# A change to a kernel

A Trainium2 kernel in Tile. Each change is traced through the code before it is run; then its result is given, and at the end why.

## The inputs

From the reference program:

~~~python
D_MODEL = 1024
BATCH = 1
SEQ = 256
DEPTH = 2
EPS = 1e-6
BLOCK = 128
MLA_HEADS = 8
MLA_Q_LORA = 256
MLA_KV_LORA = 128
MLA_NOPE = 64
MLA_ROPE = 32
MLA_V = 64
ROPE_BASE = 10000.0
DIL_HEADS = 8
DIL_HEAD_DIM = 64
DIL_PATTERNS = ((128, 1), (512, 4), (2048, 16))
SWA_Q_HEADS = 16
SWA_KV_HEADS = 2
SWA_HEAD_DIM = 64
SWA_WINDOW = 128
D_FF = -(-8 * D_MODEL // (3 * 256)) * 256
N_EVEN = (DEPTH + 1) // 2
N_ODD = DEPTH // 2
MIX_IN_A = MLA_Q_LORA + MLA_KV_LORA + MLA_ROPE
MIX_IN_B = 3 * DIL_HEADS * DIL_HEAD_DIM
MIX_IN = MIX_IN_A + MIX_IN_B
MIX_OUT = MLA_HEADS * MLA_V + DIL_HEADS * DIL_HEAD_DIM
MLA_QK = MLA_NOPE + MLA_ROPE
SWA_QKV = (SWA_Q_HEADS + 2 * SWA_KV_HEADS) * SWA_HEAD_DIM
SWA_OUT = SWA_Q_HEADS * SWA_HEAD_DIM
kernel_name = "hybrid_mla_dilated_swa_sink_trunk"
_drawn_inputs = setup_inputs
def setup_inputs(seed: int = 0) -> dict:
    key = jax.random.key(seed)
    ks = jax.random.split(key, 16)
    f32 = jnp.float32
    def w(k, shape, fan_in):
        return jax.random.normal(k, shape, f32) * (fan_in ** -0.5)
    def gain(k, shape):
        return 1.0 + 0.05 * jax.random.normal(k, shape, f32)
    return {
        "x": jax.random.normal(ks[0], (BATCH, SEQ, D_MODEL), f32),
        "attn_norm": gain(ks[1], (DEPTH, D_MODEL)),
        "ffn_norm": gain(ks[2], (DEPTH, D_MODEL)),
        "final_norm": gain(ks[3], (D_MODEL,)),
        "e_w_in": w(ks[4], (N_EVEN, D_MODEL, MIX_IN), D_MODEL),
        "e_q_norm": gain(ks[5], (N_EVEN, MLA_Q_LORA)),
        "e_kv_norm": gain(ks[6], (N_EVEN, MLA_KV_LORA)),
        "e_w_uq": w(ks[7], (N_EVEN, MLA_Q_LORA, MLA_HEADS * MLA_QK), MLA_Q_LORA),
        "e_w_ukv": w(ks[8], (N_EVEN, MLA_KV_LORA, MLA_HEADS * (MLA_NOPE + MLA_V)), MLA_KV_LORA),
        "e_w_out": w(ks[9], (N_EVEN, MIX_OUT, D_MODEL), MIX_OUT),
        "o_w_qkv": w(ks[10], (N_ODD, D_MODEL, SWA_QKV), D_MODEL),
        "o_sinks": jax.random.normal(ks[11], (N_ODD, SWA_Q_HEADS), f32),
        "o_w_out": w(ks[12], (N_ODD, SWA_OUT, D_MODEL), SWA_OUT),
        "f_w_gate_up": w(ks[13], (DEPTH, D_MODEL, 2 * D_FF), D_MODEL),
        "f_w_down": w(ks[14], (DEPTH, D_FF, D_MODEL), D_FF),
    }
def setup_inputs(seed=0):
    import zlib
    import numpy as np
    out = dict(_drawn_inputs(seed))
    spreads = {}
    factors = {'e_q_norm': 6.919, 'e_kv_norm': 4.24, 'ffn_norm': 2.78, 'o_sinks': 4.382}
    for name, (base, spread) in spreads.items():
        noise = np.random.default_rng([zlib.crc32(name.encode()), seed]).standard_normal(out[name].shape)
        drawn = base * np.exp(spread * noise) if base else spread * noise
        out[name] = __import__('jax').numpy.asarray(drawn.astype(out[name].dtype))
    for name, factor in factors.items():
        out[name] = (out[name] * factor).astype(out[name].dtype)
    return out
~~~

## The kernel

This version passes the check below.

~~~python
import math
from contextlib import ExitStack
import numpy as np
import concourse.bass as bass
import concourse.tile as tile
from concourse import mybir
from concourse._compat import with_exitstack
from concourse.masks import make_identity
F32 = mybir.dt.float32
F32R = mybir.dt.float32r
AF = mybir.ActivationFunctionType
ALU = mybir.AluOpType
P = 128
D = 1024
KT = D // P
S = 256
FF = 2816
NCH = FF // 256
EPS = 1e-6
WARM = 10
BIG = 3.0e38
MLA_SCALE = 1.0 / math.sqrt(96.0)
class Piece:
    def __init__(self, hi, lo, n):
        self.hi, self.lo, self.n = hi, lo, n
    def at(self, kt, a, b):
        return self.hi[:, kt * self.n + a : kt * self.n + b], self.lo[:, kt * self.n + a : kt * self.n + b]
@with_exitstack
def trunk(ctx: ExitStack, tc: tile.TileContext, dr):
    nc = tc.nc
    cpool = ctx.enter_context(tc.tile_pool(name="cpool", bufs=1))
    wpool = ctx.enter_context(tc.tile_pool(name="wpool", bufs=7))
    rpool = ctx.enter_context(tc.tile_pool(name="rpool", bufs=3))
    big = ctx.enter_context(tc.tile_pool(name="big", bufs=22))
    tpool = ctx.enter_context(tc.tile_pool(name="tpool", bufs=2))
    work = ctx.enter_context(tc.tile_pool(name="work", bufs=3))
    small = ctx.enter_context(tc.tile_pool(name="small", bufs=8))
    psum = ctx.enter_context(tc.tile_pool(name="psum", bufs=4, space=bass.MemoryType.PSUM))
    streams = {}
    def fetch(name, parts=1):
        src, n, kts = dr[name]
        u = streams.setdefault(name, [0, []])
        units, _, width = src.shape
        if u[0] >= units:
            return
        raw = rpool.tile([P, 2048], F32, tag="raw", name=f"raw_{name}_{u[0]}")
        per, cut = n * kts, width // parts
        for i in range(parts):
            nc.sync.dma_start(raw[:, i * cut : (i + 1) * cut], src[u[0]][:, i * cut : (i + 1) * cut])
        for i in range(width // per):
            hi = wpool.tile([P, 1024], F32R, tag="wh", name=f"wh_{name}_{u[0]}_{i}")
            lo = wpool.tile([P, 1024], F32R, tag="wl", name=f"wl_{name}_{u[0]}_{i}")
            step = min(per, cut)
            for a in range(0, per, step):
                part = raw[:, i * per + a : i * per + a + step]
                nc.scalar.copy(hi[:, a : a + step], part)
                nc.vector.tensor_sub(lo[:, a : a + step], part, hi[:, a : a + step].bitcast(F32))
            u[1].append(Piece(hi, lo, n))
        u[0] += 1
    def piece(name, i):
        while len(streams.get(name, [0, []])[1]) <= i:
            fetch(name)
        return streams[name][1][i]
    def mm3(out, act, w, first, last):
        (ah, al), (wh, wl) = act, w
        nc.tensor.matmul(out, ah, wh, start=first, stop=False)
        nc.tensor.matmul(out, ah, wl, start=False, stop=False)
        nc.tensor.matmul(out, al, wh, start=False, stop=last)
    def acc(name):
        return psum.tile([P, 512], F32, tag="acc", name=name)
    def att(tag, name):
        return psum.tile([P, 512], F32, tag=tag, bufs=1, name=name)
    turn = [0]
    def any_att(name):
        turn[0] += 1
        return att("tspo"[turn[0] % 4], name)
    def split(src, hi, lo):
        nc.scalar.copy(hi, src)
        nc.vector.tensor_sub(lo, src, hi.bitcast(F32))
    ident = cpool.tile([P, P], F32, tag="ident", name="ident")
    make_identity(nc, ident)
    mhalf = cpool.tile([P, 2], F32, tag="mhalf", name="mhalf")
    nc.gpsimd.memset(mhalf, -0.5)
    warm = cpool.tile([P, 512], mybir.dt.bfloat16, tag="warm", name="warm")
    nc.vector.memset(warm, 0.0)
    pw = acc("warm")
    for i in range(WARM):
        nc.tensor.matmul(pw, warm[:, :P], warm, start=i == 0, stop=i == WARM - 1)
    hT = [[[None] * KT for _ in range(2)] for _ in range(2)]
    def actT(b, kt):
        return hT[b][0][kt], hT[b][1][kt]
    g0 = cpool.tile([P, KT], F32, tag="g0", name="g0")
    nc.scalar.dma_start(g0, dr["g0T"])
    for q in range(4):
        fetch("c", 2 if q == 0 else 1)
        xq = big.tile([P, 512], F32, tag="big", name=f"xT{q}")
        nc.sync.dma_start(xq, dr["xT"][:, q * 512 : (q + 1) * 512])
        hi = tpool.tile([P, 512], F32R, tag="hTh", bufs=4, name=f"xTh{q}")
        lo = tpool.tile([P, 512], F32R, tag="hTl", bufs=4, name=f"xTl{q}")
        for j in range(2):
            kt = 2 * q + j
            sl = slice(j * S, (j + 1) * S)
            src = xq[:, sl]
            nc.scalar.activation(hi[:, sl], src, AF.Copy, scale=g0[:, kt : kt + 1])
            nc.vector.scalar_tensor_tensor(
                out=lo[:, sl], in0=src, scalar=g0[:, kt : kt + 1],
                in1=hi[:, sl].bitcast(F32), op0=ALU.mult, op1=ALU.subtract,
            )
            for b in range(2):
                hT[b][0][kt] = hi[:, j * S + b * P : j * S + (b + 1) * P]
                hT[b][1][kt] = lo[:, j * S + b * P : j * S + (b + 1) * P]
    pc = [acc(f"c{b}") for b in range(2)]
    for kt in range(KT):
        for b in range(2):
            mm3(pc[b][:, :416], actT(b, kt), piece("c", kt // 2).at(kt % 2, 0, 416), kt == 0, kt == KT - 1)
    fetch("b", 2)
    fetch("b", 2)
    h = [cpool.tile([P, D], F32, tag=f"h{b}", name=f"h{b}") for b in range(2)]
    for b in range(2):
        nc.sync.dma_start(h[b], dr["x"][b * P : (b + 1) * P, :])
    gqkv = cpool.tile([P, 384], F32, tag="gqkv", name="gqkv")
    nc.sync.dma_start(gqkv, dr["gqkv"])
    def rsqrt_eps(ms, name):
        w = ms.shape[1]
        r = small.tile([P, w], F32, tag="rstd", bufs=12, name=f"rstd_{name}")
        nc.vector.tensor_scalar_add(ms, ms, EPS)
        nc.gpsimd.tensor_tensor(out=r, in0=ms, in1=mhalf[:, :w], op=ALU.pow)
        return r
    def mean_squares(src, scale, dst, name):
        junk = work.tile([P, src.shape[1]], mybir.dt.bfloat16, tag="junk", bufs=1, name=f"junk_{name}")
        nc.scalar.activation(junk, src, AF.Square, scale=scale, accum_out=dst)
    def row_rstd(b, name):
        ms = small.tile([P, 1], F32, tag="ss", name=f"ss_{name}{b}")
        mean_squares(h[b], 1.0 / 32.0, ms, f"{name}{b}")
        return rsqrt_eps(ms, f"{name}{b}")
    rstd = [row_rstd(b, "n0") for b in range(2)]
    rope = cpool.tile([P, 2, 3, 64], F32, tag="rope", name="rope")
    mask = cpool.tile([P, S], F32, tag="mask", name="mask")
    fetch("uq")
    fetch("ukv")
    nc.sync.dma_start(rope, dr["rope"].rearrange("p (b t f) -> p b t f", b=2, t=3))
    nc.sync.dma_start(mask, dr["mask"])
    cT, kr = [], []
    for b in range(2):
        sc = small.tile([P, 2], F32, tag="sc", bufs=2, name=f"sc{b}")
        for j, n in enumerate((256, 128)):
            nc.vector.tensor_scalar_mul(sc[:, j : j + 1], rstd[b], 1.0 / math.sqrt(n))
        ms = small.tile([P, 2], F32, tag="ss2", name=f"ssc{b}")
        mean_squares(pc[b][:, 0:256], sc[:, 0:1], ms[:, 0:1], f"cq{b}")
        mean_squares(pc[b][:, 256:384], sc[:, 1:2], ms[:, 1:2], f"ckv{b}")
        r = rsqrt_eps(ms, f"c{b}")
        r2 = small.tile([P, 2], F32, tag="r2", bufs=2, name=f"r2{b}")
        nc.vector.tensor_scalar_mul(r2, r, rstd[b])
        cg = big.tile([P, 512], F32, tag="big", name=f"cg{b}")
        for j, (a, e) in enumerate(((0, 256), (256, 384))):
            nc.vector.scalar_tensor_tensor(
                out=cg[:, a:e], in0=pc[b][:, a:e], scalar=r2[:, j : j + 1], in1=gqkv[:, a:e],
                op0=ALU.mult, op1=ALU.mult,
            )
        c = small.tile([P, 32], F32, tag="krn", bufs=2, name=f"krn{b}")
        nc.scalar.activation(c, pc[b][:, 384:416], AF.Copy, scale=rstd[b])
        pt = any_att(f"cT{b}")
        for j in range(3):
            nc.tensor.transpose(pt[:, j * P : (j + 1) * P], cg[:, j * P : (j + 1) * P], ident)
        hi = big.tile([P, 512], F32R, tag="big", name=f"cTh{b}")
        lo = big.tile([P, 512], F32R, tag="big", name=f"cTl{b}")
        split(pt[:, :384], hi[:, :384], lo[:, :384])
        cT.append((hi, lo))
        krb = small.tile([P, 32], F32, tag="kr", bufs=2, name=f"kr{b}")
        t = [small.tile([P, 16], F32, tag="krt", bufs=4, name=f"krt{b}{i}") for i in range(2)]
        cos, nsin, sin = (rope[:, b, i, 0:16] for i in range(3))
        x1, x2 = c[:, 0:16], c[:, 16:32]
        nc.gpsimd.tensor_mul(krb[:, 0:16], x1, cos)
        nc.gpsimd.tensor_mul(krb[:, 16:32], x2, cos)
        nc.gpsimd.tensor_mul(t[0], x2, nsin)
        nc.gpsimd.tensor_mul(t[1], x1, sin)
        nc.gpsimd.tensor_add(krb[:, 0:16], krb[:, 0:16], t[0])
        nc.gpsimd.tensor_add(krb[:, 16:32], krb[:, 16:32], t[1])
        kr.append(krb)
    def ckt(b, kt):
        return cT[b][0][:, kt * P : (kt + 1) * P], cT[b][1][:, kt * P : (kt + 1) * P]
    def project(wname, base, per, groups, out, scale, name):
        jobs = []
        for j in groups:
            hold = {}
            def job(j, q, b, hold):
                if q == 0 and b == 0:
                    hold["p"] = [acc(f"{name}{j}{i}") for i in range(2)]
                for i in range(per):
                    kt = per * q + i
                    mm3(hold["p"][b], actT(b, kt), piece(wname, base(j) + q).at(i, 0, 512), kt == 0, kt == KT - 1)
                if q == KT // per - 1:
                    t = big.tile([P, 512], F32, tag="big", name=f"{name}s{j}{b}")
                    nc.scalar.activation(t, hold["p"][b], AF.Copy, scale=scale[b])
                    out[j][b] = t
            for q in range(KT // per):
                for b in range(2):
                    jobs.append(lambda j=j, q=q, b=b, hold=hold: job(j, q, b, hold))
        return jobs
    qkvB = [[None, None] for _ in range(3)]
    bjobs = project("b", lambda j: 4 * j, 2, range(3), qkvB, rstd, "b")
    for f in bjobs[:8]:
        f()
    qA = [[None, None], [None, None]]
    kA = [[None, None], [None, None]]
    vA = [None, None]
    for b in range(2):
        for half in range(2):
            pq = acc(f"pq{b}{half}")
            for kt in range(2):
                mm3(pq[:, :384], ckt(b, kt), piece("uq", kt).at(0, half * 384, (half + 1) * 384), kt == 0, kt == 1)
            t = big.tile([P, 512], F32, tag="big", name=f"qA{b}{half}")
            qA[b][half] = t[:, :384].rearrange("p (h f) -> p h f", f=96)
            nc.scalar.copy(t[:, :384], pq[:, :384])
            r = qA[b][half]
            x1, x2 = r[:, :, 64:80], r[:, :, 80:96]
            cos, nsin, sin = (rope[:, b, i, :].rearrange("p (h f) -> p h f", f=16) for i in range(3))
            tt = [work.tile([P, 4, 16], F32, tag="ropet", bufs=4, name=f"ropet{b}{half}{i}") for i in range(2)]
            nc.gpsimd.tensor_mul(tt[0], x2, nsin)
            nc.gpsimd.tensor_mul(tt[1], x1, sin)
            nc.gpsimd.tensor_mul(x1, x1, cos)
            nc.gpsimd.tensor_mul(x2, x2, cos)
            nc.gpsimd.tensor_add(x1, x1, tt[0])
            nc.gpsimd.tensor_add(x2, x2, tt[1])
        pk = acc(f"pk{b}")
        mm3(pk, ckt(b, 2), piece("ukv", 0).at(0, 0, 512), True, True)
        for half in range(2):
            t = big.tile([P, 512], F32, tag="big", name=f"kA{b}{half}")
            kA[b][half] = t[:, :384].rearrange("p (h f) -> p h f", f=96)
            nc.scalar.copy(
                kA[b][half][:, :, 0:64],
                pk[:, half * 256 : (half + 1) * 256].rearrange("p (h f) -> p h f", f=64),
            )
            nc.gpsimd.tensor_copy(kA[b][half][:, :, 64:96], kr[b].unsqueeze(1).to_broadcast([P, 4, 32]))
        pv = acc(f"pv{b}")
        mm3(pv, ckt(b, 2), piece("ukv", 0).at(0, 512, 1024), True, True)
        vA[b] = big.tile([P, 512], F32, tag="big", name=f"vA{b}")
        nc.scalar.copy(vA[b], pv)
    class Head:
        def __init__(self, name, rows, turnq, v, bias, scale, sink):
            self.name, self.rows, self.turnq, self.v = name, rows, turnq, v
            self.bias, self.scale, self.sink = bias, scale, sink
        def scores(self):
            qk, r, name = self.turnq["qk"], self.rows, self.name
            qT, kT = qk[r, 0:256], qk[r, 256:512]
            ps = att("s", f"s_{name}")
            nc.tensor.matmul(ps[:, 0:128], qT[:, 0:128], kT[:, 0:128], start=True, stop=True)
            nc.tensor.matmul(ps[:, 128:384], qT[:, 128:256], kT, start=True, stop=True)
            sn = work.tile([P, 386], F32, tag="sn", bufs=3, name=f"sn_{name}")
            e = work.tile([P, 386], F32, tag="e", bufs=4, name=f"e_{name}")
            nm = small.tile([P, 2], F32, tag="nm", name=f"nm_{name}")
            sm = small.tile([P, 2], F32, tag="sm", name=f"sm_{name}")
            rs = small.tile([P, 2], F32, tag="rs", name=f"rs_{name}")
            bias, sink = self.bias(), self.sink
            w = 0
            if sink is not None:
                nc.gpsimd.tensor_copy(sn[:, 128:130], sink.to_broadcast([P, 2]))
                w = 1
            for b, (pa, pe, a, ba) in enumerate(((0, 128, 0, 128), (128, 384, 130, 0))):
                nc.vector.tensor_tensor_reduce(
                    out=sn[:, a : a + pe - pa], in0=ps[:, pa:pe], in1=bias[:, ba:256], op0=ALU.add, op1=ALU.min,
                    scale=-self.scale, scalar=BIG if sink is None else sink, accum_out=nm[:, b : b + 1],
                )
                x, y = ((0, 128 + w), (130 - w, 386))[b]
                nc.scalar.activation(
                    e[:, x:y], sn[:, x:y], AF.Exp, bias=nm[:, b : b + 1], scale=-1.0, accum_out=sm[:, b : b + 1]
                )
            nc.vector.reciprocal(rs, sm)
            for b, (x, y) in enumerate(((0, 128), (130, 386))):
                nc.gpsimd.tensor_scalar(
                    out=e[:, x:y], in0=e[:, x:y], scalar1=rs[:, b : b + 1], scalar2=1.0, op0=ALU.mult, op1=ALU.mult
                )
            self.e = e
        def turn_p(self):
            pp = att("p", f"pT_{self.name}")
            for j, a in enumerate((0, 130, 258)):
                nc.tensor.transpose(pp[:, j * P : (j + 1) * P], self.e[:, a : a + P], ident)
            self.pT = work.tile([P, 384], F32, tag="pT", bufs=3, name=f"pTs_{self.name}")
            nc.scalar.copy(self.pT[:, 0:192], pp[:, 0:192])
            nc.vector.tensor_copy(self.pT[:, 192:384], pp[:, 192:384])
        def values(self, po, row):
            o, pT = po[row : row + 64, 0:256], self.pT
            nc.tensor.matmul(o, self.v(0), pT[:, 0:256], start=True, stop=False)
            nc.tensor.matmul(o[:, 128:256], self.v(1), pT[:, 256:384], start=False, stop=True)
    oT = [None] * 8
    def oact(b, kt):
        return oT[kt][:, b * P : (b + 1) * P], oT[kt][:, 256 + b * P : 256 + (b + 1) * P]
    def turn_qk(parts, d, store, name):
        pt = att("t", f"qkT_{name}")
        for j, t in enumerate(parts()):
            nc.tensor.transpose(pt[:d, j * P : (j + 1) * P], t, ident)
        qk = work.tile([P, 512], F32, tag="qk", bufs=3, name=f"qk_{name}")
        nc.vector.tensor_copy(qk[:d, 0:256], pt[:d, 0:256])
        nc.scalar.copy(qk[:d, 256:512], pt[:d, 256:512])
        store["qk"] = qk
    def attention(turns, heads, kt0, fill):
        n = len(heads)
        total = len(fill)
        def run(share):
            want = total - int(round(total * min(1.0, share)))
            while len(fill) > want:
                fill.pop(0)()
        def turn_of(i):
            if i < n and turns[i] is not None:
                turns[i]()
        po, step = None, 1.0 / (n + 2)
        def finish(i):
            nonlocal po
            if not 0 <= i < n:
                return
            if i % 2 == 0:
                po = att("o", f"o_{heads[i].name}")
            heads[i].values(po, 64 * (i % 2))
            if i % 2 == 1:
                o = big.tile([P, 512], F32R, tag="big", name=f"oT_{heads[i].name}")
                split(po[:, 0:256], o[:, 0:256], o[:, 256:512])
                oT[kt0 + i // 2] = o
        turn_of(0)
        turn_of(1)
        for i in range(-2, n + 1):
            t = (i + 2) * step
            if i + 2 < n:
                heads[i + 2].scores()
            run(t + step / 3)
            if 0 <= i < n:
                heads[i].turn_p()
            if i + 3 > 1:
                turn_of(i + 3)
            run(t + 2 * step / 3)
            finish(i - 1)
            run(t + step)
    turns, heads = [], []
    for i in range(8):
        st = {}
        half, k = i // 4, i % 4
        turns.append(lambda half=half, k=k, st=st, i=i: turn_qk(
            lambda: [t[half][:, k, :] for t in (qA[0], qA[1], kA[0], kA[1])], 96, st, f"a{i}"))
        heads.append(Head(
            f"a{i}", slice(0, 96), st, lambda b, i=i: vA[b][:, i * 64 : i * 64 + 64], lambda: mask, MLA_SCALE, None))
    attention(turns, heads, 0, bjobs[8:])
    biases = {}
    def bias_of(i):
        if i // 2 not in biases:
            t = work.tile([P, 2, 256], F32, tag="bias", bufs=3, name=f"bias{i // 2}")
            nc.sync.dma_start(t, dr["bias"][i // 2].rearrange("p (h f) -> p h f", f=256))
            biases[i // 2] = t
        return biases[i // 2][:, i % 2, :]
    def pairs(n, q, kd, v, bias0, sinks, name):
        turns, heads = [], []
        for i in range(n):
            if i % 2 == 0:
                st = {}
                turns.append(lambda i=i, st=st: turn_qk(
                    lambda: [q(i // 2, 0), q(i // 2, 1), kd(i // 2, 0), kd(i // 2, 1)], P, st, f"{name}{i}"))
            else:
                turns.append(None)
            r = slice(64 * (i % 2), 64 * (i % 2) + 64)
            heads.append(Head(
                f"{name}{i}", r, st, lambda b, i=i: v(i, b), lambda i=i: bias_of(bias0 + i), 0.125,
                None if sinks is None else sinks[:, i : i + 1]))
        return turns, heads
    class OutProj:
        def __init__(self, wname, name):
            self.w, self.name, self.po, self.done = wname, name, None, 0
        def one(self, kt, b):
            if self.po is None:
                self.po = [[acc(f"{self.name}{b}{n}") for n in range(2)] for b in range(2)]
            for n in range(2):
                self.mm(kt, b, n)
        def mm(self, kt, b, n):
            w = piece(self.w, kt).at(0, n * 512, n * 512 + 512)
            mm3(self.po[b][n], oact(b, kt), w, kt == 0, kt == 7)
        def jobs(self, kts):
            return [lambda kt=kt, b=b: self.one(kt, b) for kt in kts for b in range(2)]
        def finish(self, kts, g):
            for b in range(2):
                for n in range(2):
                    for kt in kts:
                        self.mm(kt, b, n)
                    new_h(b, self.po[b][n], n, g, self.name)
    out0 = OutProj("wo0", "p0")
    turns, heads = pairs(
        8, lambda p, b: qkvB[0][b][:, p * P : (p + 1) * P], lambda p, b: qkvB[1][b][:, p * P : (p + 1) * P],
        lambda i, b: vB_(i, b), 0, None, "b")
    def vB_(i, b):
        return qkvB[2][b][:, i * 64 : i * 64 + 64]
    attention(turns, heads, 4, out0.jobs(range(4)))
    def gain(i):
        t = tpool.tile([P, D], F32, tag="gain", name=f"gain{i}")
        nc.sync.dma_start(t, dr["gains"][i])
        return t
    def new_h(b, po, n, g, name):
        sl = slice(n * 512, (n + 1) * 512)
        nc.vector.tensor_add(h[b][:, sl], po, h[b][:, sl])
        hg = work.tile([P, 512], F32, tag="hg", bufs=3, name=f"hg_{name}{b}{n}")
        nc.vector.tensor_mul(hg, h[b][:, sl], g[:, sl])
        pt = any_att(f"hT_{name}{b}{n}")
        for j in range(4):
            nc.tensor.transpose(pt[:, j * P : (j + 1) * P], hg[:, j * P : (j + 1) * P], ident)
        hi = tpool.tile([P, 512], F32R, tag="hTh", bufs=4, name=f"hTh_{name}{b}{n}")
        lo = tpool.tile([P, 512], F32R, tag="hTl", bufs=4, name=f"hTl_{name}{b}{n}")
        split(pt, hi, lo)
        for j in range(4):
            hT[b][0][4 * n + j] = hi[:, j * P : (j + 1) * P]
            hT[b][1][4 * n + j] = lo[:, j * P : (j + 1) * P]
    def ffn(layer, finish, name):
        rs = [row_rstd(b, name) for b in range(2)]
        fT = []
        gu = f"gu{layer}"
        parts = {}
        def turn_f(ch):
            fs = parts[ch]
            pt = any_att(f"{name}fT{ch}")
            for b in range(2):
                for j in range(2):
                    nc.tensor.transpose(
                        pt[:, (2 * j + b) * P : (2 * j + b + 1) * P], fs[b][:, j * P : (j + 1) * P], ident
                    )
            hi = big.tile([P, 512], F32R, tag="big", name=f"{name}fTh{ch}")
            lo = big.tile([P, 512], F32R, tag="big", name=f"{name}fTl{ch}")
            split(pt, hi, lo)
            fT.append((hi, lo))
        for ch in range(NCH):
            pg = [acc(f"{name}g{ch}{b}") for b in range(2)]
            order = [(b, kt) for b in range(2) for kt in range(KT)] if ch == 0 else [
                (b, 2 * q + j) for q in range(4) for b in range(2) for j in range(2)
            ]
            for i, (b, kt) in enumerate(order):
                mm3(pg[b], actT(b, kt), piece(gu, 4 * ch + kt // 2).at(kt % 2, 0, 512), kt == 0, kt == KT - 1)
                if i == 7 and ch:
                    turn_f(ch - 1)
            fs = []
            for b in range(2):
                sl = work.tile([P, 256], F32, tag="silu", bufs=2, name=f"{name}s{ch}{b}")
                nc.scalar.activation(sl, pg[b][:, 0:256], AF.Silu, scale=rs[b])
                f = work.tile([P, 256], F32, tag="f", bufs=4, name=f"{name}f{ch}{b}")
                nc.vector.scalar_tensor_tensor(
                    out=f, in0=pg[b][:, 256:512], scalar=rs[b], in1=sl, op0=ALU.mult, op1=ALU.mult
                )
                fs.append(f)
            parts[ch] = fs
        def fact(b, kt):
            a = (2 * (kt % 2) + b) * P
            return tuple(t[:, a : a + P] for t in fT[kt // 2])
        pd = [[acc(f"{name}d{b}{n}") for n in range(2)] for b in range(2)]
        nk, last = 2 * NCH, 4
        dn = f"dn{layer}"
        for kt in range(nk - last):
            for b in range(2):
                for n in range(2):
                    mm3(pd[b][n], fact(b, kt), piece(dn, kt).at(0, n * 512, n * 512 + 512), kt == 0, False)
            if kt == 1:
                turn_f(NCH - 1)
        for b in range(2):
            for n in range(2):
                for kt in range(nk - last, nk):
                    mm3(pd[b][n], fact(b, kt), piece(dn, kt).at(0, n * 512, n * 512 + 512), False, kt == nk - 1)
                finish(b, n, pd[b][n])
    g = gain(0)
    out0.finish(range(4, 8), g)
    g1 = gain(1)
    ffn(0, lambda b, n, po: new_h(b, po, n, g1, "f0"), "f0")
    rstd1 = [row_rstd(b, "n1") for b in range(2)]
    nsink = cpool.tile([P, 16], F32, tag="nsink", name="nsink")
    sinks = cpool.tile([P, 16], F32, tag="sinks", name="sinks")
    nc.sync.dma_start(sinks, dr["sinks"])
    nc.vector.tensor_scalar_mul(nsink, sinks, -1.0)
    pkv = [acc(f"kv{b}") for b in range(2)]
    for b in range(2):
        for kt in range(KT):
            mm3(pkv[b][:, :256], actT(b, kt), piece("kv", kt // 4).at(kt % 4, 0, 256), kt == 0, kt == KT - 1)
    kd, vC = [], []
    for b in range(2):
        t = big.tile([P, 512], F32, tag="big", name=f"kvC{b}")
        for i in range(2):
            nc.scalar.activation(
                t[:, i * P : (i + 1) * P].rearrange("p (r f) -> p r f", f=64),
                pkv[b][:, i * 64 : i * 64 + 64].unsqueeze(1).to_broadcast([P, 2, 64]),
                AF.Copy, scale=rstd1[b],
            )
        nc.scalar.activation(t[:, 256:384], pkv[b][:, 128:256], AF.Copy, scale=rstd1[b])
        kd.append(t)
        vC.append(t)
    qC = [[None, None], [None, None]]
    for f in project("qc", lambda j: 4 * j, 2, [0], qC, rstd1, "qC"):
        f()
    out1 = OutProj("wo1", "p1")
    turns, heads = pairs(
        16, lambda p, b: qC[p // 4][b][:, (p % 4) * P : (p % 4 + 1) * P],
        lambda p, b: kd[b][:, (p // 4) * P : (p // 4 + 1) * P],
        lambda i, b: vC[b][:, 256 + 64 * (i // 8) : 256 + 64 * (i // 8) + 64], 8, nsink, "c")
    attention(turns[:8], heads[:8], 0, project("qc", lambda j: 4 * j, 2, [1], qC, rstd1, "qC"))
    attention(turns[8:], heads[8:], 4, out1.jobs(range(4)))
    g = gain(2)
    out1.finish(range(4, 8), g)
    gf = gain(3)
    ssf = [small.tile([P, 2], F32, tag="ssf", bufs=2, name=f"ssf{b}") for b in range(2)]
    def finish(b, n, po):
        sl = slice(n * 512, (n + 1) * 512)
        nc.vector.tensor_add(h[b][:, sl], po, h[b][:, sl])
        mean_squares(h[b][:, sl], 1.0 / 32.0, ssf[b][:, n : n + 1], f"fin{b}{n}")
        if n == 1:
            tot = small.tile([P, 1], F32, tag="ss", name=f"tot{b}")
            nc.vector.tensor_add(tot, ssf[b][:, 0:1], ssf[b][:, 1:2])
            r = rsqrt_eps(tot, f"fin{b}")
            for m in range(2):
                s2 = slice(m * 512, (m + 1) * 512)
                o = work.tile([P, 512], F32, tag="hg", bufs=3, name=f"out{b}{m}")
                nc.vector.scalar_tensor_tensor(
                    out=o, in0=h[b][:, s2], scalar=r, in1=gf[:, s2], op0=ALU.mult, op1=ALU.mult
                )
                nc.sync.dma_start(dr["out"][b * P : (b + 1) * P, s2], o)
    ffn(1, finish, "f1")
def _pack(w, n, kts, per_unit=2):
    k, cols = w.shape
    t = w.reshape(k // (P * kts), kts, P, cols // n, n).transpose(3, 0, 2, 1, 4)
    t = t.reshape(-1, P, kts * n)
    m = t.shape[0] // per_unit
    return np.ascontiguousarray(t.reshape(m, per_unit, P, kts * n).transpose(0, 2, 1, 3).reshape(m, P, -1))
def _tables():
    q = np.arange(P)[:, None]
    j = np.arange(S)[None, :]
    d = q + P - j
    neg = np.float64(-1.0e30)
    mask = np.where(d >= 0, 0.0, neg)
    m = (d <= 128) * 1.0 + ((d % 4 == 0) & (d <= 512)) * 1.0 + ((d % 16 == 0) & (d <= 2048)) * 1.0
    m = np.where(d >= 0, m, 0.0)
    lnm = np.where(m > 0, np.log(np.maximum(m, 1.0)), neg)
    heads = []
    for i in range(8):
        s = 2.0 ** -(i + 1)
        heads.append(np.where(m > 0, (lnm - s * d) * 8.0, neg))
    for i in range(16):
        s = 2.0 ** (-(i + 1) / 2.0)
        heads.append(np.where((d >= 0) & (d < 128), -s * d * 8.0, neg))
    bias = np.stack(heads).reshape(12, 2, P, S).transpose(0, 2, 1, 3).reshape(12, P, 2 * S)
    inv = np.float32(10000.0) ** (-np.arange(0, 32, 2, dtype=np.float32) / np.float32(32))
    ang = np.arange(S, dtype=np.float32)[:, None] * inv[None, :].astype(np.float32)
    cos, sin = np.cos(ang), np.sin(ang)
    rope = np.stack([np.tile(t, (1, 4)) for t in (cos, -sin, sin)], axis=1)
    rope = rope.reshape(2, P, 3, 64).transpose(1, 0, 2, 3).reshape(P, 384)
    f = lambda a: np.ascontiguousarray(a.astype(np.float32))
    return f(mask), f(bias), f(rope)
def kernel(**inputs):
    import concourse.bacc as _bacc
    from concourse.bass_utils import run_bass_kernel_spmd as _run
    a = {k: np.asarray(v) for k, v in inputs.items()}
    x = a["x"][0]
    rows = lambda t: np.ascontiguousarray(np.broadcast_to(t, (P,) + t.shape))
    win = a["e_w_in"][0]
    ukv = a["e_w_ukv"][0].reshape(P, 8, 2, 64).transpose(0, 2, 1, 3).reshape(P, 1024)
    wqkv = a["o_w_qkv"][0]
    mask, bias, rope = _tables()
    arrays = {
        "x": np.ascontiguousarray(x),
        "xT": np.ascontiguousarray(x.T.reshape(KT, P, S).transpose(1, 0, 2).reshape(P, KT * S)),
        "g0T": np.ascontiguousarray(a["attn_norm"][0].reshape(KT, P).T),
        "gqkv": rows(np.concatenate([a["e_q_norm"][0], a["e_kv_norm"][0]])),
        "gains": np.stack([rows(t) for t in (a["ffn_norm"][0], a["attn_norm"][1], a["ffn_norm"][1], a["final_norm"])]),
        "sinks": rows(a["o_sinks"][0]),
        "mask": mask,
        "bias": bias,
        "rope": rope,
    }
    weights = {
        "c": (win[:, :416], 416, 2, 1),
        "b": (win[:, 416:], 512, 2, 2),
        "uq": (a["e_w_uq"][0], 768, 1, 2),
        "ukv": (ukv, 1024, 1, 1),
        "wo0": (a["e_w_out"][0], 1024, 1, 2),
        "kv": (wqkv[:, 1024:], 256, 4, 2),
        "qc": (wqkv[:, :1024], 512, 2, 2),
        "wo1": (a["o_w_out"][0], 1024, 1, 2),
    }
    for l in range(2):
        gu = a["f_w_gate_up"][l].reshape(D, 2, NCH, 256).transpose(0, 2, 1, 3).reshape(D, 2 * FF)
        weights[f"gu{l}"] = (gu, 512, 2, 2)
        weights[f"dn{l}"] = (a["f_w_down"][l], 1024, 1, 2)
    for name, (w, n, kts, per) in weights.items():
        arrays["w_" + name] = _pack(w, n, kts, per)
    nc = _bacc.Bacc("TRN2", target_bir_lowering=False, num_devices=1)
    ins, dr = {}, {}
    for name, t in arrays.items():
        ins[f"in_{name}_dram"] = t
        ap = nc.dram_tensor(f"in_{name}_dram", t.shape, mybir.dt.from_np(t.dtype), kind="ExternalInput").ap()
        if name.startswith("w_"):
            dr[name[2:]] = (ap, weights[name[2:]][1], weights[name[2:]][2])
        else:
            dr[name] = ap
    dr["out"] = nc.dram_tensor("out_0_dram", (S, D), F32, kind="ExternalOutput").ap()
    with tile.TileContext(nc) as tc:
        trunk(tc, dr)
    r = _run(nc, [ins], core_ids=[0])
    return r.results[0]["out_0_dram"].reshape(1, S, D)
~~~

## The check

Each version is built for the chip and then run in the instruction-level simulator with its race detector on. The run must end, and the outputs must be finite and agree with the reference within bounds. A version can fail by a data race, a semaphore race, a deadlock, NaN or inf, wrong values, a read of memory that it has not written, or a refusal by the build. The simulator fills memory that was never written with NaN and refuses most reads of bytes that still belong to an earlier tile. Tile gives a tile its slot at its first write; tiles of one tag take their slots in the order in which the code first writes them, while other ready work may be reordered; a deadlock over slots is found when the kernel is built.

## Change 1, to the kernel above

~~~diff
--- before.py
+++ after.py
@@ -17,7 +17,7 @@
 FF = 2816
 NCH = FF // 256
 EPS = 1e-6
-WARM = 10
+WARM = 7
 BIG = 3.0e38
 MLA_SCALE = 1.0 / math.sqrt(96.0)
 class Piece:
@@ -37,30 +37,40 @@
     small = ctx.enter_context(tc.tile_pool(name="small", bufs=8))
     psum = ctx.enter_context(tc.tile_pool(name="psum", bufs=4, space=bass.MemoryType.PSUM))
     streams = {}
-    def fetch(name, parts=1):
+    def load(name, parts=1):
         src, n, kts = dr[name]
-        u = streams.setdefault(name, [0, []])
-        units, _, width = src.shape
-        if u[0] >= units:
-            return
-        raw = rpool.tile([P, 2048], F32, tag="raw", name=f"raw_{name}_{u[0]}")
-        per, cut = n * kts, width // parts
+        st = streams.setdefault(name, {"next": 0, "raw": [], "pieces": []})
+        u = st["next"]
+        st["next"] += 1
+        width = src.shape[2]
+        raw = rpool.tile([P, 2048], F32, tag="raw", name=f"raw_{name}_{u}")
+        cut = width // parts
         for i in range(parts):
-            nc.sync.dma_start(raw[:, i * cut : (i + 1) * cut], src[u[0]][:, i * cut : (i + 1) * cut])
+            nc.sync.dma_start(raw[:, i * cut : (i + 1) * cut], src[u][:, i * cut : (i + 1) * cut])
+        st["raw"].append((raw, width, cut, u))
+    def part_weight(name):
+        _, n, kts = dr[name]
+        st = streams[name]
+        raw, width, cut, u = st["raw"].pop(0)
+        per = n * kts
         for i in range(width // per):
-            hi = wpool.tile([P, 1024], F32R, tag="wh", name=f"wh_{name}_{u[0]}_{i}")
-            lo = wpool.tile([P, 1024], F32R, tag="wl", name=f"wl_{name}_{u[0]}_{i}")
-            step = min(per, cut)
+            hi = wpool.tile([P, 1024], F32R, tag="wh", name=f"wh_{name}_{u}_{i}")
+            lo = wpool.tile([P, 1024], F32R, tag="wl", name=f"wl_{name}_{u}_{i}")
+            step = min(per, cut, 512 if per > 768 else per)
             for a in range(0, per, step):
                 part = raw[:, i * per + a : i * per + a + step]
                 nc.scalar.copy(hi[:, a : a + step], part)
                 nc.vector.tensor_sub(lo[:, a : a + step], part, hi[:, a : a + step].bitcast(F32))
-            u[1].append(Piece(hi, lo, n))
-        u[0] += 1
+            st["pieces"].append(Piece(hi, lo, n))
+    def fetch(name, parts=1):
+        load(name, parts)
+        part_weight(name)
     def piece(name, i):
-        while len(streams.get(name, [0, []])[1]) <= i:
-            fetch(name)
-        return streams[name][1][i]
+        while name not in streams or len(streams[name]["pieces"]) <= i:
+            if name not in streams or not streams[name]["raw"]:
+                load(name)
+            part_weight(name)
+        return streams[name]["pieces"][i]
     def mm3(out, act, w, first, last):
         (ah, al), (wh, wl) = act, w
         nc.tensor.matmul(out, ah, wh, start=first, stop=False)
@@ -92,9 +102,14 @@
     g0 = cpool.tile([P, KT], F32, tag="g0", name="g0")
     nc.scalar.dma_start(g0, dr["g0T"])
     for q in range(4):
-        fetch("c", 2 if q == 0 else 1)
         xq = big.tile([P, 512], F32, tag="big", name=f"xT{q}")
-        nc.sync.dma_start(xq, dr["xT"][:, q * 512 : (q + 1) * 512])
+        if q == 0:
+            nc.sync.dma_start(xq[:, 0:256], dr["xT"][:, 0:256])
+            fetch("c", 2)
+            nc.sync.dma_start(xq[:, 256:512], dr["xT"][:, 256:512])
+        else:
+            fetch("c")
+            nc.sync.dma_start(xq, dr["xT"][:, q * 512 : (q + 1) * 512])
         hi = tpool.tile([P, 512], F32R, tag="hTh", bufs=4, name=f"xTh{q}")
         lo = tpool.tile([P, 512], F32R, tag="hTl", bufs=4, name=f"xTl{q}")
         for j in range(2):
@@ -133,15 +148,17 @@
         ms = small.tile([P, 1], F32, tag="ss", name=f"ss_{name}{b}")
         mean_squares(h[b], 1.0 / 32.0, ms, f"{name}{b}")
         return rsqrt_eps(ms, f"{name}{b}")
-    rstd = [row_rstd(b, "n0") for b in range(2)]
+    rstd = []
     rope = cpool.tile([P, 2, 3, 64], F32, tag="rope", name="rope")
     mask = cpool.tile([P, S], F32, tag="mask", name="mask")
-    fetch("uq")
-    fetch("ukv")
+    load("b")
+    load("uq")
+    load("ukv")
     nc.sync.dma_start(rope, dr["rope"].rearrange("p (b t f) -> p b t f", b=2, t=3))
     nc.sync.dma_start(mask, dr["mask"])
     cT, kr = [], []
     for b in range(2):
+        rstd.append(row_rstd(b, "n0"))
         sc = small.tile([P, 2], F32, tag="sc", bufs=2, name=f"sc{b}")
         for j, n in enumerate((256, 128)):
             nc.vector.tensor_scalar_mul(sc[:, j : j + 1], rstd[b], 1.0 / math.sqrt(n))
@@ -199,7 +216,7 @@
         return jobs
     qkvB = [[None, None] for _ in range(3)]
     bjobs = project("b", lambda j: 4 * j, 2, range(3), qkvB, rstd, "b")
-    for f in bjobs[:8]:
+    for f in bjobs[:12]:
         f()
     qA = [[None, None], [None, None]]
     kA = [[None, None], [None, None]]
@@ -215,13 +232,14 @@
             r = qA[b][half]
             x1, x2 = r[:, :, 64:80], r[:, :, 80:96]
             cos, nsin, sin = (rope[:, b, i, :].rearrange("p (h f) -> p h f", f=16) for i in range(3))
+            eng = nc.gpsimd if half else nc.vector
             tt = [work.tile([P, 4, 16], F32, tag="ropet", bufs=4, name=f"ropet{b}{half}{i}") for i in range(2)]
-            nc.gpsimd.tensor_mul(tt[0], x2, nsin)
-            nc.gpsimd.tensor_mul(tt[1], x1, sin)
-            nc.gpsimd.tensor_mul(x1, x1, cos)
-            nc.gpsimd.tensor_mul(x2, x2, cos)
-            nc.gpsimd.tensor_add(x1, x1, tt[0])
-            nc.gpsimd.tensor_add(x2, x2, tt[1])
+            eng.tensor_mul(tt[0], x2, nsin)
+            eng.tensor_mul(tt[1], x1, sin)
+            eng.tensor_mul(x1, x1, cos)
+            eng.tensor_mul(x2, x2, cos)
+            eng.tensor_add(x1, x1, tt[0])
+            eng.tensor_add(x2, x2, tt[1])
         pk = acc(f"pk{b}")
         mm3(pk, ckt(b, 2), piece("ukv", 0).at(0, 0, 512), True, True)
         for half in range(2):
@@ -231,7 +249,7 @@
                 kA[b][half][:, :, 0:64],
                 pk[:, half * 256 : (half + 1) * 256].rearrange("p (h f) -> p h f", f=64),
             )
-            nc.gpsimd.tensor_copy(kA[b][half][:, :, 64:96], kr[b].unsqueeze(1).to_broadcast([P, 4, 32]))
+            nc.vector.tensor_copy(kA[b][half][:, :, 64:96], kr[b].unsqueeze(1).to_broadcast([P, 4, 32]))
         pv = acc(f"pv{b}")
         mm3(pv, ckt(b, 2), piece("ukv", 0).at(0, 512, 1024), True, True)
         vA[b] = big.tile([P, 512], F32, tag="big", name=f"vA{b}")
@@ -267,7 +285,7 @@
                 )
             nc.vector.reciprocal(rs, sm)
             for b, (x, y) in enumerate(((0, 128), (130, 386))):
-                nc.gpsimd.tensor_scalar(
+                nc.vector.tensor_scalar(
                     out=e[:, x:y], in0=e[:, x:y], scalar1=rs[:, b : b + 1], scalar2=1.0, op0=ALU.mult, op1=ALU.mult
                 )
             self.e = e
@@ -337,7 +355,7 @@
             lambda: [t[half][:, k, :] for t in (qA[0], qA[1], kA[0], kA[1])], 96, st, f"a{i}"))
         heads.append(Head(
             f"a{i}", slice(0, 96), st, lambda b, i=i: vA[b][:, i * 64 : i * 64 + 64], lambda: mask, MLA_SCALE, None))
-    attention(turns, heads, 0, bjobs[8:])
+    attention(turns, heads, 0, bjobs[12:])
     biases = {}
     def bias_of(i):
         if i // 2 not in biases:
@@ -495,21 +513,26 @@
     out1.finish(range(4, 8), g)
     gf = gain(3)
     ssf = [small.tile([P, 2], F32, tag="ssf", bufs=2, name=f"ssf{b}") for b in range(2)]
+    outs = [[], []]
     def finish(b, n, po):
         sl = slice(n * 512, (n + 1) * 512)
         nc.vector.tensor_add(h[b][:, sl], po, h[b][:, sl])
         mean_squares(h[b][:, sl], 1.0 / 32.0, ssf[b][:, n : n + 1], f"fin{b}{n}")
+        o = work.tile([P, 512], F32, tag="hg", bufs=3, name=f"out{b}{n}")
+        nc.vector.tensor_mul(o, h[b][:, sl], gf[:, sl])
+        outs[b].append(o)
         if n == 1:
             tot = small.tile([P, 1], F32, tag="ss", name=f"tot{b}")
-            nc.vector.tensor_add(tot, ssf[b][:, 0:1], ssf[b][:, 1:2])
-            r = rsqrt_eps(tot, f"fin{b}")
-            for m in range(2):
-                s2 = slice(m * 512, (m + 1) * 512)
-                o = work.tile([P, 512], F32, tag="hg", bufs=3, name=f"out{b}{m}")
-                nc.vector.scalar_tensor_tensor(
-                    out=o, in0=h[b][:, s2], scalar=r, in1=gf[:, s2], op0=ALU.mult, op1=ALU.mult
-                )
-                nc.sync.dma_start(dr["out"][b * P : (b + 1) * P, s2], o)
+            nc.vector.scalar_tensor_tensor(
+                out=tot, in0=ssf[b][:, 0:1], scalar=EPS, in1=ssf[b][:, 1:2], op0=ALU.add, op1=ALU.add
+            )
+            r = small.tile([P, 1], F32, tag="rstd", bufs=12, name=f"rstd_fin{b}")
+            nc.gpsimd.tensor_tensor(out=r, in0=tot, in1=mhalf[:, :1], op=ALU.pow)
+            o0, o1 = outs[b]
+            nc.vector.tensor_scalar_mul(o1, o1, r)
+            nc.scalar.activation(o0, o0, AF.Copy, scale=r)
+            nc.sync.dma_start(dr["out"][b * P : (b + 1) * P, 512:1024], o1)
+            nc.scalar.dma_start(dr["out"][b * P : (b + 1) * P, 0:512], o0)
     ffn(1, finish, "f1")
 def _pack(w, n, kts, per_unit=2):
     k, cols = w.shape
~~~

### Trace

1. Hunks, in order.
- `WARM` 10 to 7: fewer matmuls into the `warm` acc bank.
- `fetch` becomes `load` (tag `raw`, 3 slots, DMA) and `part_weight` (tags `wh`/`wl`, 7 slots each), with a new `step`; `piece` drives both.
- First loads: `xq` for q=0 arrives in two halves around `fetch("c", 2)`.
- `rstd` is built inside the `cT` loop; `load("b")`, `load("uq")`, `load("ukv")` replace two fetches.
- `bjobs[:12]` and `bjobs[12:]`: four more projection jobs before the q/k/v projections, tag `acc`.
- Rope for half 0, the `kr` copy and the softmax scaling move to VectorE.
- Final `finish`: gain product first, tiles `hg`, scaling on two engines, one output DMA on the scalar queue.

2. `WARM`. `start=i == 0, stop=i == WARM - 1` follows the constant; the tile `pw` is never read. Seven matmuls instead of ten change no value. Closed.

3. Weight streams, bookkeeping. `load` appends `(raw, width, cut, u)` and `part_weight` pops index 0, so order is FIFO per name. `load("b")` after two fetches takes u=2 and leaves one raw pending. `piece("b", 4)` finds 4 pieces, raw non-empty, so it parts u=2, giving pieces 4 and 5. `piece("uq", 0)` parts the pending unit: `_pack` of 256 x 768 with per_unit 2 gives one unit of width 1536 and two pieces. `ukv` has one unit of width 1024. The removed guard `u[0] >= units` matters only for requests past the end; the explicit loads stay inside.

4. Raw slots. Tiles in order: c0, c1, c2, c3, b0, b1, b2, uq0, ukv0. The three pending tiles b2, uq0, ukv0 fill all three slots. The next raw allocation is b3, requested by `piece("b", 6)` inside the first attention, after b2, uq0 and ukv0 have been parted. No cycle.

5. The new `step`. Line: `step = min(per, cut, 512 if per > 768 else per)`, then `for a in range(0, per, step)` with `part = raw[:, i * per + a : i * per + a + step]`. Does `step` divide `per` for every stream?
- uq: per 768, step 768. One trip.
- b, gu, qc: per 512*2 = 1024, step 512. Trips 0 and 512, end 1024.
- ukv, wo, dn, kv: per 1024, step 512. Fine.
- c: `(win[:, :416], 416, 2, 1)` gives n=416, kts=2, per=832, width=832.

6. Stream c by hand. Unit 0 is `fetch("c", 2)`: cut = 832 // 2 = 416, step = min(832, 416, 512) = 416; trips 0 and 416 end at 832. Right. Unit 1 is `fetch("c")`: cut = 832, step = min(832, 832, 512) = 512; trips a=0 (columns 0:512) and a=512 (columns 512:1024). The second trip passes the 832 columns of the unit by 192.

7. Who writes `raw_c_1[:, 832:1024]`? The only writer of the tile is the DMA `raw[:, i * cut : (i + 1) * cut]` with i=0 and cut=832, which writes columns 0:832. The tile is [P, 2048], so the slice is legal for the builder, and `hi[:, 512:1024]` fits its 1024 columns. So `nc.scalar.copy(hi[:, a : a + step], part)` reads 192 columns per partition that nothing wrote. Only c0 has a raw slot before c1, and c0 writes just 832 columns of its own. No fuller tile such as b0 precedes c1, so those bytes were never written. The old code had step = min(832, 832) = 832 and one trip ending at 832.

8. Would the extra columns reach a result? The matmul takes `.at(kt % 2, 0, 416)`, so columns up to 832 only; columns 832:1024 of `hi` and `lo` are unused. The outputs would not carry the fill. The read itself still occurs, in the ScalarE copy and again in `tensor_sub`, on every schedule. The same happens in c2 and c3.

9. First loads of x. `xq[:, 0:256]` and `xq[:, 256:512]` together cover the 512 columns read by j=0 and j=1. The gain `g0` is loaded earlier. Closed.

10. `rstd = []` is filled by `rstd.append(row_rstd(b, "n0"))` before `rstd[b]` is read in the same trip, and holds both entries when `project` is called. `h[b]` is loaded earlier. Closed.

11. acc banks. With `bjobs[:12]`, the tiles b10 and b11 stay open until the first attention runs `bjobs[12:]`. Four acc slots minus two leaves two for pq, pk, pv. Could one of these wait for b10 for ever? Slots are taken from a free pool, and each of pq, pk, pv is emptied by a `nc.scalar.copy` that depends on no later job. Two free slots suffice; under a free pool there is no cycle. Open groups sit in separate banks, so no `first_mm` clears another's bits.

12. wh/wl slots: before pq, b4 and b5 follow b0..b3, then uq0, uq1, ukv0. b0..b3 are last read by `bjobs[:8]`, which comes before. Fits seven.

13. VectorE moves. `tensor_mul` on SBUF operands, all starting at partition 0, so no pair of inputs starts in different quadrants. The in-place `x1`, `x2` products follow the reads into `tt`, and Tile orders them. The `kr` copy reads a broadcast, legal for VectorE. `tensor_scalar` with a [P, 1] pointer and an immediate is legal in place.

14. Final `finish`. `out00` and `out01` are held until n == 1 of b=0, then released by their DMAs; out10 takes the third `hg` slot, and out11 waits for one of the first two. No cycle. Algebra: `(ss0 + EPS) + ss1`, then power -0.5, then o = h * g * r: the same value. Each `ssf` column is written before `tot`. The two DMAs write disjoint column halves.

15. Weighing. The remaining hunks close; the acc slots in step 11 are the riskiest of them, closed by the free pool. Steps 6 and 7 give a certain fault, and it comes early: parting c1 reads raw columns 832:1024, which no instruction wrote. Since the fill is NaN, it could also be seen as a NaN on the way, but the fault is the unwritten read. The forecast is a failure by a read of never-written memory at the c stream.

Verdict before the run: it reads memory that it has not written, or goes out of bounds (chance of passing: 4 in 100).

### Result

The version read memory that it had not written, or went out of bounds.

~~~text
RuntimeError: Attempt to read data for sbuf tensor raw_c_1_117 (id: 17) accessed memory that's partially uninitialized
~~~

## Trying a fix

Steps 6 and 7 found this fault: `raw_c_1` in the message is their unit 1 of stream c; 117 and id 17 are likely the tool's own numbering. A repair can supply a `step` that divides `per`; halving wide pieces keeps the split, for c2 and c3 too.

~~~diff
--- before.py
+++ after.py
@@ -57,5 +57,5 @@
             hi = wpool.tile([P, 1024], F32R, tag="wh", name=f"wh_{name}_{u}_{i}")
             lo = wpool.tile([P, 1024], F32R, tag="wl", name=f"wl_{name}_{u}_{i}")
-            step = min(per, cut, 512 if per > 768 else per)
+            step = min(per, cut, per // 2 if per > 768 else per)
             for a in range(0, per, step):
                 part = raw[:, i * per + a : i * per + a + step]
~~~

Every c unit is now cut at 0 and 416 and ends at 832, exactly where its DMA writes end. Streams of 1024 keep 512, and uq keeps 768. No tile or slot is added. The remaining risk is a second fault the early stop hid; a deadlock over slots (the two acc banks held by b10 and b11, the three pending raw tiles, or the final `hg` tiles) is not one, since it is found when the kernel is built, and the version above was built. All of these slots count through without a cycle, and the trace closed the remaining hunks, so a pass is likely. Chance of passing: 92 in 100.

The patched version passed the check.

The run confirms that halving pieces wider than 768 removes the unwritten read; the patched version was not run on a chip. It cures the fault, adds no ordering, and gives up no part of the change: c is still split, at 416 instead of 512. Clamping the last slice at `per` in the loop would serve as well, so a `step` that divides `per` is not the only repair. The pass covers the remaining hunks together and proves none of them alone.

## Why change 1 failed

The rule that a read of unwritten bytes is refused comes from the stated check. Before the change, `step = min(per, cut)` always divided `per`: for stream c it was 416 or 832. By the code, the bad read stays inside the [P, 2048] tile, and the matmuls take no column past 832. A chip would only copy unused values; only the checker objects (not run on a chip).

The trace in hindsight. The forecast was right, and steps 6 and 7 decided it. The recount agrees: 1024 - 832 = 192 columns. Step 8 rightly found those columns unused by the matmuls. The patched version keeps the pending raw loads, the twelve early projection jobs, the engine moves and the new `finish`, so its pass supports, in the simulator and for all of them together, what steps 4 and 11 to 14 closed by reasoning.

To carry over. When a copy loop's chunk becomes a fixed width without clamping the end, divide every stream's length by it, here 832 by 512, and compare the last slice with what the DMA wrote.
